# A change to a kernel

A Trainium2 kernel in raw Bass. Each change is traced through the code before it is run; then its result is given, and at the end why.

## The inputs

From the reference program:

~~~python
D_MODEL = 1024
BATCH = 1
SEQ = 512
DEPTH = 1
N_MEM = 256
CONV_CH = D_MODEL
CONV_WIDTH = 31
N_HEADS = 8
HEAD_DIM = D_MODEL // N_HEADS
ATTN_W = N_HEADS * HEAD_DIM
IDX_HEADS = 8
IDX_DIM = 64
TOPK_MAX = 256
Q_BLOCK = 128
X_HEADS = 4
X_HEAD_DIM = 128
X_W = X_HEADS * X_HEAD_DIM
D_FF = 4 * D_MODEL
EPS = 1e-6
IN_SIZES = (CONV_CH, CONV_CH, ATTN_W, ATTN_W, ATTN_W, IDX_HEADS * IDX_DIM, IDX_DIM, IDX_HEADS, D_MODEL, D_MODEL)
IN_WIDTH = sum(IN_SIZES)
ML_HEADS = 4
ML_QK = 64
ML_V = 128
ML_CONV = 4
ML_CHUNK = 64
MLA_HEADS = 8
MLA_NOPE = 64
MLA_ROPE = 32
MLA_V = 64
MLA_Q_RANK = 256
MLA_KV_RANK = 128
ROPE_THETA = 10000.0
D_FF_2 = 4 * D_MODEL
ML_WIDTH = ML_HEADS * ML_V
MLA_WIDTH = MLA_HEADS * MLA_V
MIX_WIDTH = ML_WIDTH + MLA_WIDTH
QK_COLS = 2 * ML_HEADS * ML_QK
GATE_COLS = 2 * ML_HEADS
IN_WIDTH_2 = QK_COLS + 2 * ML_WIDTH + GATE_COLS + MLA_Q_RANK + MLA_KV_RANK + MLA_ROPE
_drawn_inputs = setup_inputs
def setup_inputs(seed=0):
    out = dict(first_inputs(seed))
    for name, value in second_inputs(seed + 1).items():
        if name != "x":
            out[name + "_2"] = value
    return out
def setup_inputs(seed=0):
    import zlib
    import numpy as np
    out = dict(_drawn_inputs(seed))
    spreads = {}
    factors = {'norm_mix_g': 3.359,
     'b_gate': 8.0,
     'conv_ln_g': 5.128,
     'conv_ln_b': 5.342,
     'norm_x_g': 8.0,
     'norm_mem_g': 8.0,
     'conv_b_2': 15.195,
     'q_norm_2': 7.379,
     'kv_norm_2': 2.695,
     'norm_ffn_g': 4.187,
     'ml_head_norm_2': 7.511}
    for name, (base, spread) in spreads.items():
        noise = np.random.default_rng([zlib.crc32(name.encode()), seed]).standard_normal(out[name].shape)
        drawn = base * np.exp(spread * noise) if base else spread * noise
        out[name] = jnp.asarray(drawn.astype(out[name].dtype))
    for name, factor in factors.items():
        out[name] = (out[name] * factor).astype(out[name].dtype)
    return out
~~~

## The kernel

This version passes the check below. Parts that the changes do not touch are left out, as marked.

~~~python
from contextlib import ExitStack
import numpy as np
import concourse.bass as bass
from concourse import mybir
ALU = mybir.AluOpType
ACT = mybir.ActivationFunctionType
AX = mybir.AxisListType
F32 = mybir.dt.float32
F32R = mybir.dt.float32r
I32 = mybir.dt.int32
P = 128
D = 1024
KB = D // P
# ... lines 14 to 32 left out
MLA_V = 64
HALVES = 6
UPS = 4 * HALVES
BY_ORDER = ("L11", "S1", "S3", "S2", "L22", "L12", "S4")
SLOT = {name: n for n, name in enumerate(BY_ORDER)}
LEFT = ("L11", "L21", "L22", "L12")
SLOT["L21"] = SLOT["S1"]
M1, M5, M7, M6, M4, M2, M3 = range(7)
E1, O1, O2, T1, T3, T2, T4 = range(7)
PRODUCTS = 7
PARTS_DONE = 2 * PRODUCTS
WHOLE_STEPS = 7
def done_before(s, g):
    return (PARTS_DONE * HALVES + KB) * s + PARTS_DONE * g
def evac_before(s, g):
# ... lines 48 to 53 stand in the diff
    return (10 * HALVES + KB) * s + 10 * g
def b_at(s, j, n):
    g, p = j // 4, j // 2 % 2
    if evens_first(s, g):
        return b_before(s, g) + (2 * p + n if n <= 2 else 2 + 3 * p + n)
    return b_before(s, g) + 5 * p + n
def sum_at(s, j, n):
    g, p = j // 4, j // 2 % 2
    if evens_first(s, g):
        return 8 * (HALVES * s + g) + (p + n if n == 1 else 1 + 3 * p + n)
    return 8 * (HALVES * s + g) + 4 * p + n
RING = 4
AHEAD = 3
X_FILLED = (0, 2, 3, 5, 6, 7, 8, 9)
POOL_ADDS = (0, 2, 4)
# ... lines 69 to 71 left out
STAGES = [("V", 8), ("KI", 1), ("QI", 4), ("MK", 4), ("MV", 4), ("C", 16), ("G", 13), ("ATT", 16),
          ("GL", 3), ("AO", 8), ("CO", 8), ("MX", 8), ("QX", 4), ("OX", 4), ("FF1", 40), ("CQ", 2), ("CKV", 1),
          ("KR", 1), ("QK", 4), ("UQ", 2), ("UKV", 1), ("OA", 1), ("VM", 4), ("OM", 3), ("WO", 8), ("FF2", 40)]
CH = {}
_n = 0
for _name, _count in STAGES:
    CH[_name] = _n
    _n += _count
CHUNKS = _n
OUTS = [("V", 8), ("KI", 1), ("QI", 4), ("MK", 4), ("MV", 2), ("C", 16), ("G", 13), ("ATT", 16),
        ("GL", 3), ("AO", 8), ("CO", 8), ("MX", 8), ("QX", 4), ("OX", 8), ("FF1", 40), ("CQ", 2), ("CKV", 1),
        ("KR", 1), ("QK", 4), ("UQ", 8), ("UKV", 8), ("OA", 1), ("VM", 4), ("OM", 3), ("WO", 11), ("FF2", 44)]
# ... lines 84 to 88 left out
DVE_FROM = O["AO"]
# ... lines 90 to 126 left out
angles centred cn_hi_done cn_ready cn_scaled conv_done convact_ready cq_squared f_sq floors_done
# ... lines 128 to 136 left out
topk_step uq_out vm_rows wi_copied wi_turned x2_done x2_gained apart_hi apart_lo dn_sum dn_done dn_evac b_sum b_cast b_ready y_pool y_scaled y_written half_done half_rooted half_sums part_sq part_ssq qk_tanh post_tree post_sq first_w first_x
# ... lines 138 to 158 left out
def program(nc, stream, xT, memT, cols_in, consts_in, pos_in, out):
    with ExitStack() as ctx:
# ... lines 161 to 229 left out
        ff_t = at("ff_t", [P, 2, T], TMP0)
# ... lines 231 to 296 left out
        ps = [ctx.enter_context(nc.psum_tensor(f"bank{i}", [P, 512], F32)) for i in range(8)]
# ... lines 298 to 300 left out
        w_lo_done = sem("w_lo_done")
        chunk_done = sem("chunk_done")
        evac_act = sem("evac_act")
        evac_dve = sem("evac_dve")
# ... lines 305 to 311 left out
        sems = {n: sem(n) for n in SEMAPHORES.split()}
# ... lines 313 to 339 left out
        NAME = ("FF1", "FF2")
        def ff_chunk_at(s, j):
            return CH[NAME[s]] + j
        def ff_out_at(s, j):
            return O[NAME[s]] + j
        def up_bank(s, j):
            if s == 1 and j in (4, 5):
                return j + 2
            return ff_out_at(s, j) % RING
# ... lines 349 to 351 left out
        def _(sp):
# ... lines 353 to 366 left out
            def left(s, g, which):
                q = HALVES * s + g
                for name, last in zip(LEFT, (M1, M5, M4, M2)):
# ... lines 370 to 375 left out
                    else:
                        sp.wait_ge(chunk_done, CH["FF2"])
                    sp.dma_start(dn_raw[:, SLOT[name], :], stream[CHUNKS + 4 * q + LEFT.index(name)]
                                 ).then_inc(dn_landed[LEFT.index(name)], 16)
            with sp.Fori(1, CH["FF1"] // RING) as i:
# ... lines 381 to 385 left out
            for c in range(CH["FF1"] // RING * RING, CH["FF1"]):
                ring(c)
            left(0, 0, ("L11", "L21"))
            ring(CH["FF1"])
            left(0, 0, ("L22", "L12"))
            for c in range(CH["FF1"] + 1, CH["FF1"] + 4):
                ring(c)
            for g in range(HALVES):
                if g > 0:
                    left(0, g, LEFT)
                for j in range(4):
                    ring(CH["FF1"] + 4 * (g + 1) + j)
            for c in range(CH["FF1"] + UPS + 4, CH["FF2"] + 4):
                ring(c)
            left(1, 0, LEFT)
            for c in range(CH["FF2"] + 4, CH["FF2"] + 10):
                ring(c)
            left(1, 1, LEFT)
            for c in range(CH["FF2"] + 10, CH["FF2"] + 12):
                ring(c)
            for g in range(2, HALVES):
                left(1, g, LEFT)
                for j in range(4):
                    ring(CH["FF2"] + 4 * (g + 1) + j)
            for c in range(CH["FF2"] + UPS + 4, CHUNKS):
# ... lines 411 to 422 left out
        def _(pool):
            nc.gpsimd.memset(conv_in[:, :, 0:PAD], 0.0).then_inc(sems["pad_zeroed"], 1)
            def remainder(c, j):
                pool.wait_ge(w_hi_done, c + 1)
                nc.gpsimd.tensor_tensor(w_lo[:, j, :], w_raw[:, j, :], w_hi[:, j, :].bitcast(F32),
                                        ALU.subtract).then_inc(w_lo_done, 1)
            def late_rest(s, g):
                q = HALVES * s + g
                pool.wait_ge(sems["b_ready"], b_at(s, 4 * g + 2, 5))
                pool.wait_ge(sems["dn_sum"], 4 * q + 4)
                for name in ("S2", "L22", "L12", "S4"):
# ... lines 434 to 436 left out
                                            ).then_inc(sems["apart_lo"], 1)
            last = CH["FF2"] // RING
            mix = CH["WO"] // RING
            spare = slice(NOPE + ROPE, P)
            def first_remainder(half, done):
                t = slice(half * T, half * T + T)
                nc.gpsimd.tensor_tensor(w_lo[:, 0, t], w_raw[:, 0, t], w_hi[:, 0, t].bitcast(F32), ALU.subtract
                                        ).then_inc(done, 1)
            pool.wait_ge(sems["apart_hi"], 1)
            first_remainder(0, sems["apart_lo"])
            pool.wait_ge(w_hi_done, 1)
            first_remainder(1, w_lo_done)
            pool.wait_ge(w_lo_done, RING)
            with pool.Fori(1, CH["FF1"] // RING) as i:
                for j in range(RING):
# ... lines 452 to 461 stand in the diff
                remainder(c, c % RING)
            pool.wait_ge(sems["pv_done"], 4 * MLA_G)
            pool.wait_ge(w_lo_done, CH["CQ"] // RING * RING)
            nc.gpsimd.memset(qh[spare, :, :], 0.0).then_inc(sems["qk_rows_zeroed"], 1)
            pool.wait_ge(sems["qk_rows_zeroed"], 1)
            for c in range(CH["CQ"] // RING * RING, CH["OA"]):
                remainder(c, c % RING)
            pool.wait_ge(sems["cn_ready"], 3)
            pool.wait_ge(w_lo_done, CH["OA"])
            nc.gpsimd.memset(kh[spare, :, :], 0.0).then_inc(sems["qk_rows_zeroed"], 1)
            pool.wait_ge(sems["qk_rows_zeroed"], 2)
            for c in range(CH["OA"], CH["OM"]):
                remainder(c, c % RING)
            def second_residual(unit, steps):
# ... lines 476 to 494 left out
            for c in range(CH["OM"], CH["WO"] + 1):
                remainder(c, c % RING)
# ... lines 497 to 499 left out
            remainder(CH["WO"] + 1, 1)
# ... lines 501 to 503 left out
            remainder(CH["WO"] + 2, 2)
            ml_lo(2)
            remainder(CH["WO"] + 3, 3)
            ml_lo(3)
            with pool.Fori(mix + 1, last) as i:
                for j in range(RING):
                    remainder(RING * i + j, j)
            def post_add(h, j):
                t = slice(h * HT, h * HT + HT)
                pool.wait_ge(sems["post_scaled"], KB * h + j + 1)
                pool.wait_ge(sems["x2_done"], KB)
                nc.gpsimd.tensor_tensor(res[:, j, t], res[:, j, t], mixed[:, j, t], ALU.add
                                        ).then_inc(sems["post_added"], 1)
            remainder(CH["FF2"], 0)
            for j in range(1, KB):
                post_add(0, j)
            pool.wait_ge(w_lo_done, CH["FF2"] + 3)
# ... lines 521 to 529 stand in the diff
            for g in range(2, HALVES):
                for c in range(CH["FF2"] + 4 * g, CH["FF2"] + 4 * g + 4):
                    remainder(c, c % RING)
                late_rest(1, g)
            for c in range(CH["FF2"] + UPS, CHUNKS):
                remainder(c, c % RING)
            for h in range(2):
                t = slice(h * HT, h * HT + HT)
                for j in POOL_ADDS:
                    pool.wait_ge(sems["y_scaled"], h * KB + j + 1)
                    nc.gpsimd.tensor_tensor(y_out[:, j, t], ffy[:, j, t], res[:, j, t], ALU.add
                                            ).then_inc(sems["y_pool"], 1)
        @block.tensor
        def _(pe):
            def mm(o, l, r, start=True, stop=True):
# ... lines 545 to 549 left out
            def bank_free(o, first=None):
                if (o if first is None else first) >= DVE_FROM + RING:
                    pe.wait_ge(evac_dve, o - RING + 1 - DVE_FROM)
                elif first is not None or RING <= o <= DVE_FROM:
                    pe.wait_ge(evac_act, o - RING + 1)
            def chunk(c, slot, o, bank, hi, lo, width=T, ready=None, base=0, first=None, ks=range(KB)):
                if ks[0] == 0:
                    pe.wait_ge(w_lo_done, c + 1)
                    if o is not None:
                        bank_free(o, first)
                for k in ks:
                    if ready is not None:
# ... lines 562 to 577 left out
            def token_major(c0, o0, blocks, hi, lo, ready=None, base=0, beside=None, first=0):
                for t in range(first, RING):
                    slot = (c0 + t) % RING
                    for b in range(blocks):
                        if beside is not None:
                            beside(t, b)
                        if b == 0:
                            pe.wait_ge(w_lo_done, c0 + t + 1)
                        if t == 0:
                            bank_free(o0 + b)
                        for kk in range(2):
                            k = 2 * t + kk
                            if ready is not None and b == 0:
# ... lines 591 to 600 left out
            def stat(n, bank, parts, width=T):
                for k, (s, v, part) in enumerate(parts):
                    if s is not None:
# ... lines 604 to 606 left out
            def token_scales(squares, src, n, part=None, last=None):
                if part in (None, 0):
                    pe.wait_ge(*squares)
                    if last is not None:
                        pe.wait_ge(*last[0])
                    for tb in range(TB):
                        b = slice(tb * P, (tb + 1) * P)
                        m = mm(ps[STAT][:, tb:tb + 1], src[:, b], ones[:, 0:1], True, last is None)
                        if last is not None:
# ... lines 616 to 622 left out
            def attend(G0, n_heads, score, value, hook=None):
# ... lines 624 to 650 left out
                for n in range(n_units):
                    if n + 2 < n_units:
                        scores(n + 2)
                    if hook is not None:
# ... lines 655 to 666 left out
            def first_values():
# ... lines 668 to 673 left out
                for kk in range(2):
                    w = slice(kk * T, (kk + 1) * T)
                    pe.wait_ge(w_lo_done if kk else sems["apart_lo"], 1)
# ... lines 677 to 712 left out
            def mem_values(t, b):
                c, o = CH["MV"] + t, O["MV"] + b
                if b == 0:
                    pe.wait_ge(w_lo_done, c + 1)
# ... lines 717 to 769 left out
            pe.wait_ge(evac_act, DVE_FROM)
# ... lines 771 to 778 left out
            def xq_chunk(h, ks=range(KB)):
                if ks[0] == 0:
                    last = O["QX"] + (h - RING if h < XH - 1 else 0)
                    pe.wait_ge(evac_dve, last + 1 - DVE_FROM)
# ... lines 783 to 791 left out
            def x_score(G, qb, o):
                h = G - X_G
                pe.wait_ge(evac_dve, O["QX"] + h + 1 - DVE_FROM)
# ... lines 795 to 798 left out
            for j in range(XH):
                c = CH["OX"] + j
                pe.wait_ge(w_lo_done, c + 1)
# ... lines 802 to 813 left out
            def ff_up(s, j, ks=range(KB), ready=None, base=0):
                c, o = ff_chunk_at(s, j), ff_out_at(s, j)
                g = j // 4
                if g > 0 and ks[0] == 0 and up_bank(s, j) < RING:
                    pe.wait_ge(sems["dn_evac"], evac_before(s, min(g, HALVES) - 1) + 2 * (M4 + 1))
                chunk(c, c % RING, o if up_bank(s, j) < RING else None, up_bank(s, j), a_hi, a_lo, T, ready, base, ks=ks)
# ... lines 820 to 823 left out
                    o = ps[banks[h]][:, :]
                    for p in range(2):
                        t = slice(h * P, h * P + P)
                        xh, xl = f7_hi[:, p, x, t], f7_lo[:, p, x, t]
                        wh, wl = dn_top[n][:, p * T:p * T + T], dn_rest[:, n, p * T:p * T + T]
                        mm(o, xh, wh, p == 0, False)
                        mm(o, xh, wl, False, False)
                        m = mm(o, xl, wh, False, p == 1)
                    m.then_inc(sems["dn_done"], 1)
            def ff_down(s, g, norm=None):
                last, evac = 4 * g + 2, evac_before(s, g)
                if g > 0:
                    pe.wait_ge(sems["dn_evac"], evac_before(s, g - 1) + 2 * (M2 + 1))
                pe.wait_ge(sems["b_ready"], b_at(s, last, 1))
                product(s, g, M1, E1, (4, 5))
# ... lines 839 to 851 stand in the diff
                if norm is not None:
                    pe.wait_ge(sems["stat_root"], 9)
                product(s, g, M6, T2, (2, 3))
                pe.wait_ge(sems["dn_evac"], evac + 2 * (M7 + 1))
                product(s, g, M4, T4, (0, 1))
                pe.wait_ge(sems["dn_evac"], evac + 2 * (M1 + 1))
                pe.wait_ge(sems["b_ready"], b_at(s, last, 5))
                product(s, g, M2, O1, (4, 5))
                pe.wait_ge(sems["dn_evac"], evac + 2 * (M5 + 1))
                product(s, g, M3, O2, (6, 7))
            def turn_block(s, i):
                if i == 0:
                    pe.wait_ge(sems["dn_evac"], evac_before(s, HALVES) + WHOLE_STEPS)
                if i >= RING:
                    pe.wait_ge(sems["dn_evac"], added_at(s, i - RING))
# ... lines 867 to 870 left out
            def ff_last(s, downs):
# ... lines 872 to 876 left out
                for j in range(UPS + KB, UPS + KB + downs):
                    c, o = ff_chunk_at(s, j), ff_out_at(s, j)
# ... lines 879 to 910 left out
            for t in range(2):
                c = CH["UQ"] + t
                pe.wait_ge(w_lo_done, c + 1)
# ... lines 914 to 926 left out
            pe.wait_ge(w_lo_done, c + 1)
# ... lines 928 to 941 left out
            def turn_gates():
                pe.wait_ge(evac_dve, O["VM"] - DVE_FROM)
# ... lines 944 to 950 left out
            def values_step(tb, k):
                c, o = CH["VM"] + k // 2, O["VM"] + tb
                if tb == 0 and k % 2 == 0:
                    pe.wait_ge(w_lo_done, c + 1)
                if k == 0:
                    pe.wait_ge(evac_dve, o - DVE_FROM)
# ... lines 957 to 966 left out
            def gate_step(j, k):
                c, o = CH["OM"] + j, O["OM"] + j
                if k == 0:
                    pe.wait_ge(evac_dve, o - DVE_FROM)
# ... lines 971 to 978 left out
            def ml_step(h, st):
# ... lines 980 to 989 left out
                if 4 <= st < 4 + TB:
# ... lines 991 to 993 left out
                    if h == 0:
                        pe.wait_ge(evac_dve, O["VM"] + jb + 1 - DVE_FROM)
# ... lines 996 to 1053 left out
            pe.wait_ge(evac_dve, O["OA"] - DVE_FROM)
# ... lines 1055 to 1075 left out
            def wo_step(j, i):
                c, o, k = CH["WO"] + j, O["WO"] + j, order[i]
                if i == 0:
                    pe.wait_ge(w_lo_done, c + 1)
                    if j == 0:
                        pe.wait_ge(evac_dve, O["WO"] - DVE_FROM)
# ... lines 1082 to 1102 left out
            def wo_part(n, ks=range(KB)):
                j, a, b = WO_PARTS[n]
                c, o = CH["WO"] + j, O["WO"] + WO_WHOLE + n
                if ks[0] == 0:
                    if a == 0:
                        pe.wait_ge(w_lo_done, c + 1)
# ... lines 1109 to 1138 left out
            def up_half(j, h, k):
                c, o = CH["FF2"] + j, O["FF2"] + j
                t = slice(h * HT, h * HT + HT)
                if h == 0 and k == 0:
                    pe.wait_ge(w_lo_done, c + 1)
                    bank_free(o)
                pe.wait_ge(sems["hg_ready"], KB * (3 + h) + k + 1)
                m = three(ps[o % RING][:, t], w_slot(w_hi, c % RING, k), w_slot(w_lo, c % RING, k),
                          a_hi[:, k, t], a_lo[:, k, t], k == 0, k == KB - 1)
                if h == 1 and k == KB - 1:
                    m.then_inc(chunk_done, 1)
            for j in range(2):
                for k in range(3):
                    up_half(j, 0, k)
            for k in range(3, KB):
                up_half(0, 0, k)
                up_half(1, 0, k)
                if k == 3:
                    wo_sums(1)
            for k in range(KB):
# ... lines 1159 to 1166 stand in the diff
                mm(ps[2][:, :], ones, mixed[:, 0, :]).then_inc(sems["post_summed"], 1)
            ff_up(1, 3)
            ff_up(1, 4)
            ff_up(1, 5)
            ff_down(1, 0, norm_pre_mlp)
            ff_up(1, 6)
            ff_up(1, 7)
            ff_down(1, 1)
            for g in range(2, HALVES):
                for j in range(4 * g, 4 * g + 4):
                    ff_up(1, j)
                ff_down(1, g)
            ff_last(1, WHOLE)
            def end_part(n, ks=range(KB)):
                j, a, b = PARTS[n]
                c, o = CHUNKS - KB + j, O["FF2"] + UPS + KB + n
                if ks[0] == 0:
                    if a == 0:
                        pe.wait_ge(w_lo_done, c + 1)
# ... lines 1186 to 1220 left out
        def _(act):
# ... lines 1222 to 1228 left out
            def round_to(c):
                while rounded[0] <= min(c + AHEAD, CHUNKS - 1):
                    n = rounded[0]
                    round_chunk(n, n % RING, n // RING + 1)
                    rounded[0] += 1
            def root(n, dst, bank, scale, width=T, sums=None):
                if sums is None:
# ... lines 1236 to 1239 left out
            def empty(c, o, dst, rows=slice(0, P), width=T, row_block=None):
                if row_block is None:
# ... lines 1242 to 1245 left out
            def attend(G0, n_heads, hook=None, after=None):
# ... lines 1247 to 1268 left out
                for n in range(n_units):
                    if hook is not None:
# ... lines 1271 to 1276 left out
                    if after is not None:
# ... lines 1278 to 1343 left out
            for n in range(3 * IDX_HEADS):
# ... lines 1345 to 1348 left out
                A.activation(relu[:, n % 2, 0:(qb + 1) * P], ps[6 + n % 2][:, 0:(qb + 1) * P], ACT.Relu,
# ... lines 1350 to 1396 left out
            act.wait_ge(evac_act, DVE_FROM)
# ... lines 1398 to 1427 left out
            def residual(e, hset, i, gain, dst_hi, done, src=None, gain_g=None):
                src = res if src is None else src
                act.wait_ge(*done)
                if dst_hi is not None:
# ... lines 1432 to 1435 left out
                if gain_g is not None:
# ... lines 1437 to 1439 left out
            for j in range(KB):
                round_to(CH["MX"] + j)
                residual(0, 0, j, col("norm_x_g", j), b_hi, (evac_dve, O["MX"] + j + 1 - DVE_FROM))
# ... lines 1443 to 1449 left out
            for j in range(KB):
                round_to(CH["OX"] + j // 2)
                residual(1, 1, j, col("norm_ffn_g", j), a_hi, (evac_dve, O["OX"] + j + 1 - DVE_FROM))
            round_to(CH["FF1"])
            def top(s, g, *names):
                q = HALVES * s + g
                for name in names:
                    n = SLOT[name]
                    if name in LEFT:
                        act.wait_ge(dn_landed[LEFT.index(name)], LANDED_X + 16 * (q + 1))
                    else:
                        act.wait_ge(sems["dn_sum"], 4 * q + {"S3": 1, "S1": 2, "S2": 3, "S4": 4}[name])
                    if g > 0:
                        act.wait_ge(sems["dn_done"], done_before(s, g - 1) + 2 * (n + 1))
                    else:
# ... lines 1465 to 1470 stand in the diff
                A.activation(ff_f[:, j % 4, :], ff_t[:, j % 2, :], ACT.Square).then_inc(sems["f_sq"], 1)
            def even_casts(s, j):
                f, p = 32 * s + j, j // 2 % 2
                act.wait_ge(sems["f_sq"], f + 1)
                if j >= 4:
                    act.wait_ge(sems["dn_done"], done_before(s, j // 4))
                A.copy(f7_hi[:, p, E1, :], ff_f[:, j % 4, 0:HT]).then_inc(sems["b_cast"], 1)
                act.wait_ge(sems["b_sum"], sum_at(s, j, 1))
                A.copy(f7_hi[:, p, T1, :], t1_of(p)).then_inc(sems["b_cast"], 1)
            def odd_casts(s, j):
                f, p = 32 * s + j, j // 2 % 2
                act.wait_ge(sems["b_sum"], sum_at(s, j, 2))
                A.copy(f7_hi[:, p, T3, :], comb[:, 1, :]).then_inc(sems["b_cast"], 1)
                act.wait_ge(sems["b_sum"], sum_at(s, j, 4))
                A.copy(f7_hi[:, p, T2:T4 + 1, :], comb[:, 2:4, :]).then_inc(sems["b_cast"], 1)
                act.wait_ge(sems["f_sq"], f + 1)
                A.copy(f7_hi[:, p, O1:O2 + 1, :], ff_f[:, j % 4, :].rearrange("p (h t) -> p h t", h=2)
                       ).then_inc(sems["b_cast"], 1)
            def ff_half(s, g):
                j = 4 * g
                square_up(s, j)
                even_casts(s, j)
                top(s, g, "S2", "L22")
                square_up(s, j + 1)
                odd_casts(s, j + 1)
                top(s, g, "L12", "S4")
                square_up(s, j + 2)
                even_casts(s, j + 2)
                square_up(s, j + 3)
                odd_casts(s, j + 3)
                round_to(ff_chunk_at(s, j + 7) - AHEAD)
            def ff_last(s, last, beside=None, downs=KB):
                for j in range(UPS, UPS + KB + downs):
                    if beside is not None:
                        beside(j - UPS)
                    round_to(ff_chunk_at(s, j))
                    o, i = ff_out_at(s, j), j - UPS
                    if i < KB:
                        f = 32 * s + j
                        act.wait_ge(evac_dve, o + 1 - DVE_FROM)
                        if i >= 2:
                            act.wait_ge(sems["b_ready"], b_before(s, HALVES) + i - 1)
                        A.activation(ff_f[:, i % 2, :], ff_t[:, i % 2, :], ACT.Square).then_inc(sems["f_sq"], 1)
                        act.wait_ge(sems["f_sq"], f + 1)
                        A.copy(b_hi[:, i, :], ff_f[:, i % 2, :]).then_inc(sems["b_cast"], 1)
                    else:
                        last(i - KB, o)
            rr = slice(NOPE, NOPE + ROPE)
            def rotary(j):
                if j == 0:
                    act.wait_ge(sems["dn_done"], done_before(0, HALVES))
                    act.wait_ge(sems["gains_ready"], 2)
                    act.dma_start(posi[:, :], pos_in.to_broadcast([P, T])).then_inc(sems["late_landed"], 16)
                if j == KB + 5:
# ... lines 1525 to 1535 stand in the diff
            odd_casts(0, 1)
            square_up(0, 3)
            top(0, 0, "L22")
            odd_casts(0, 3)
            top(0, 0, "L12", "S4")
            round_to(CH["FF1"] + 7 - AHEAD)
            for g in range(1, HALVES):
                top(0, g, "L11", "S1", "S3")
                ff_half(0, g)
            ff_last(0, lambda i, o: residual(
                2, 2, i, g2g[:, i:i + 1], a_hi, (evac_dve, o + 1 - DVE_FROM), gain_g=col("norm_final_g", i)),
                rotary)
            round_to(CH["CQ"])
            root(4, rstd[:, :], STAT, 1.0 / D)
# ... lines 1550 to 1553 left out
            for i in range(3):
                act.wait_ge(evac_dve, O["CQ"] + i + 1 - DVE_FROM)
                A.activation(cq_sq[:, i, :], cq[:, i, :], ACT.Square).then_inc(sems["cq_squared"], 1)
                round_to(CH["CQ"] + 1 + i)
            act.wait_ge(evac_dve, O["KR"] + 1 - DVE_FROM)
# ... lines 1559 to 1580 left out
            def open_gate(j):
                act.wait_ge(evac_dve, (O["OA"] if j == 0 else O["OM"] + j - 1) + 1 - DVE_FROM)
# ... lines 1583 to 1692 left out
            for j in range(WO_WHOLE):
                round_to(CH["WO"] + j)
                residual(3, None, j, None, None, (evac_dve, O["WO"] + j + 1 - DVE_FROM), src=mixed)
            def wo_square(n):
                j, a, b = WO_PARTS[n]
                act.wait_ge(evac_dve, O["WO"] + WO_WHOLE + n + 1 - DVE_FROM)
# ... lines 1699 to 1722 left out
            round_to(CH["FF2"] - AHEAD)
# ... lines 1724 to 1728 left out
            round_to(CH["FF2"] + 1 - AHEAD)
# ... lines 1730 to 1736 left out
            round_to(CH["FF2"] + 2 - AHEAD)
            post_row(0, 6)
            half_root(1, 2, STAT)
            post_row(0, 7)
            for j in range(LATE_SQUARES, KB):
                post_square(0, j)
            round_to(CH["FF2"])
            for j in range(KB):
                post_row(1, j)
            top(1, 0, "L11")
            square_up(1, 0)
            square_up(1, 1)
            even_casts(1, 0)
            top(1, 0, "S1")
            round_to(CH["FF2"] + 1)
            square_up(1, 2)
# ... lines 1753 to 1767 stand in the diff
            square_up(1, 6)
            top(1, 1, "S3")
            even_casts(1, 6)
            odd_casts(1, 5)
            top(1, 1, "S2")
            square_up(1, 7)
            odd_casts(1, 7)
            top(1, 1, "L22", "L12", "S4")
            round_to(CH["FF2"] + 11 - AHEAD)
            for g in range(2, HALVES):
                top(1, g, "L11", "S1", "S3")
                ff_half(1, g)
            def end_square(n):
                j, a, b = PARTS[n]
                act.wait_ge(evac_dve, O["FF2"] + UPS + KB + n + 1 - DVE_FROM)
# ... lines 1783 to 1794 left out
        def _(dve):
# ... lines 1796 to 1814 left out
            def attend(G0, n_heads, hook=None):
# ... lines 1816 to 1836 left out
                for n in range(n_units):
# ... lines 1838 to 1842 left out
                    if hook is not None:
# ... lines 1844 to 1859 left out
            def weights_lo(c):
                j = c % RING
                dve.wait_ge(w_hi_done, c + 1)
                dve.wait_ge(w_lo_done, c)
                V.tensor_tensor(w_lo[:, j, :], w_raw[:, j, :], w_hi[:, j, :].bitcast(F32), ALU.subtract
                                ).then_inc(w_lo_done, 1)
            for k in range(KB):
                if k >= 2 and k % 2 == 0:
                    weights_lo(k // 2)
# ... lines 1869 to 1979 left out
            def tap(j, k, acc, start=None, out=None):
                u, w = conv_in[:, j, k:k + T], col("conv_w", j * TAPS + k)
                out = acc if out is None else out
# ... lines 1983 to 1985 left out
                else:
                    dve.wait_ge(sems["tap_done"], latest[j])
                    m = V.scalar_tensor_tensor(out=out, in0=u, scalar=w, in1=acc if start is None else start,
# ... lines 1989 to 2013 left out
            def ln_add(k, src):
                dve.wait_ge(sems["ln_added"], k - 1 + (KB - 1) * (src is ln_sq))
# ... lines 2016 to 2070 left out
            for j in range(KB):
# ... lines 2072 to 2074 left out
                dve.wait_ge(evac_dve, O["CO"] + j + 1 - DVE_FROM)
# ... lines 2076 to 2094 left out
            def accumulate(o, t, i, own=True):
                if own:
                    dve.wait_ge(evac_dve, o - DVE_FROM)
# ... lines 2098 to 2121 left out
            def left_sum(s, g, name):
                q = HALVES * s + g
                base = done_before(s, g - 1)
                def slot(name):
                    return dn_raw[:, SLOT[name], :]
                def landed(name):
                    dve.wait_ge(dn_landed[LEFT.index(name)], LANDED_X + 16 * (q + 1))
                if name == "S3":
                    landed("L11")
                    landed("L21")
                    if g > 0:
                        dve.wait_ge(sems["dn_done"], base + 2 * (M7 + 1))
                    ins = V.tensor_tensor(slot("S3"), slot("L11"), slot("L21"), ALU.subtract)
                elif name == "S1":
                    landed("L22")
                    dve.wait_ge(sems["dn_sum"], 4 * q + 1)
                    ins = V.tensor_tensor(slot("S1"), slot("L21"), slot("L22"), ALU.add)
                elif name == "S2":
                    if g > 0:
                        dve.wait_ge(sems["dn_done"], base + 2 * (M6 + 1))
                    dve.wait_ge(sems["dn_sum"], 4 * q + 2)
                    ins = V.tensor_tensor(slot("S2"), slot("S1"), slot("L11"), ALU.subtract)
                else:
                    landed("L12")
                    if g > 0:
                        dve.wait_ge(sems["dn_done"], base + 2 * (M3 + 1))
                    dve.wait_ge(sems["dn_sum"], 4 * q + 3)
                    ins = V.tensor_tensor(slot("S4"), slot("L12"), slot("S2"), ALU.subtract)
                ins.then_inc(sems["dn_sum"], 1)
            def early_rest(s, g, name):
                q, n = HALVES * s + g, SLOT[name]
                dve.wait_ge(sems["apart_hi"], APART + PRODUCTS * q + n + 1)
                dve.wait_ge(sems["apart_lo"], APART + PRODUCTS * q + n)
                dve.wait_ge(sems["dn_sum"], 4 * q + 3)
                V.tensor_tensor(dn_rest[:, n, :], dn_raw[:, n, :], dn_top[n].bitcast(F32), ALU.subtract
# ... lines 2157 to 2163 stand in the diff
            def even_block(s, j):
                f, p = 32 * s + j, j // 2 % 2
                block_f = ff_f[:, j % 4, :]
                dve.wait_ge(sems["f_sq"], f + 1)
                if j >= 4:
                    dve.wait_ge(sems["b_ready"], b_at(s, j - 4, 5))
                V.tensor_tensor(t1_of(p), block_f[:, HT:T], block_f[:, 0:HT], ALU.subtract
                                ).then_inc(sems["b_sum"], 1)
            def even_lo(s, j):
                p = j // 2 % 2
                dve.wait_ge(sems["b_cast"], b_at(s, j, 1))
                V.tensor_tensor(f7_lo[:, p, E1, :], ff_f[:, j % 4, 0:HT], f7_hi[:, p, E1, :].bitcast(F32), ALU.subtract
                                ).then_inc(sems["b_ready"], 1)
                dve.wait_ge(sems["b_cast"], b_at(s, j, 2))
                V.tensor_tensor(f7_lo[:, p, T1, :], t1_of(p), f7_hi[:, p, T1, :].bitcast(F32), ALU.subtract
                                ).then_inc(sems["b_ready"], 1)
            def odd_block(s, j):
                f, p = 32 * s + j, j // 2 % 2
                even_f, odd_f = ff_f[:, (j - 1) % 4, :], ff_f[:, j % 4, :]
                dve.wait_ge(sems["f_sq"], f + 1)
# ... lines 2184 to 2221 left out
            def ff_half(s, g):
                j = 4 * g
                left_sum(s, g, "S4")
                evict_up(s, j)
                early_rest(s, g, "L11")
                even_block(s, j)
                even_lo(s, j)
                early_rest(s, g, "S1")
                evict_up(s, j + 1)
                odd_block(s, j + 1)
                early_rest(s, g, "S3")
                evict_up(s, j + 2)
                even_block(s, j + 2)
                even_lo(s, j + 2)
                evict_up(s, j + 3)
                odd_block(s, j + 3)
                take_products(s, g)
            def ff_whole(s):
                top, end = slice(0, 2), slice(2, 4)
# ... lines 2241 to 2244 left out
                whole(0, ytok[:, top, low], a1[:, :, :])
# ... lines 2246 to 2248 left out
                whole(5, ytok[:, top, high], u2[:, :, :])
# ... lines 2250 to 2264 left out
            def ff_last(s, dst, last, beside=None, downs=KB):
                for j in range(UPS, UPS + KB + downs):
                    o, i = ff_out_at(s, j), j - UPS
                    if beside is not None:
                        beside(i)
                    dve.wait_ge(chunk_done, ff_chunk_at(s, j) + 1)
                    bank = ps[o % RING][:, :]
                    if i < KB:
                        f = 32 * s + j
                        dve.wait_ge(sems["f_sq"], f - 1)
                        V.scalar_tensor_tensor(out=ff_t[:, i % 2, :], in0=bank, scalar=0.0, in1=rstd[:, :],
# ... lines 2276 to 2283 left out
                    else:
                        if i == KB:
                            dve.wait_ge(sems["dn_evac"], added_at(s, KB - 1))
                        dve.wait_ge(evac_dve, o - DVE_FROM)
# ... lines 2288 to 2310 left out
                    dst, turn_off, off = ((sinT, 0.0, 0.0), (cosT, 0.25, float(np.pi / 2)))[j - KB - 1]
                    n = 2 + 6 * (j - KB - 1)
                    stepwise(V.tensor_scalar(kq, ang, 1.0 / TWO_PI, turn_off, ALU.mult, ALU.add), n + 1)
                    stepwise(V.tensor_scalar(kq, kq, ROUND, ROUND, ALU.add, ALU.subtract), n + 2)
                    src = ang
                    for i, part in enumerate((PI_HI, PI_MID, PI_LO)):
                        stepwise(V.scalar_tensor_tensor(out=dst, in0=kq, scalar=-part, in1=src, op0=ALU.mult,
                                                        op1=ALU.add), n + 3 + i)
                        src = dst
                    stepwise(V.tensor_scalar(dst, dst, off, PI_SAFE, ALU.add, ALU.min), n + 6)
                    V.tensor_scalar(dst, dst, -PI_SAFE, None, ALU.max).then_inc(sems["angles"], 1)
                if j == 2 * KB - 1:
                    dve.wait_ge(sems["sines"], 2)
                    V.tensor_scalar(sinT, sinT, con("misc", 1, SIGN_COL), None, ALU.mult
                                    ).then_inc(sems["rope_step"], 1)
# ... lines 2326 to 2345 stand in the diff
            for g in range(1, HALVES):
                left_sum(0, g, "S3")
                left_sum(0, g, "S1")
                left_sum(0, g, "S2")
                ff_half(0, g)
            ff_whole(0)
            ff_last(0, res, last_ff1, rotary)
            rt = ssq
            inverse(4, rstd[:, :])
            V.tensor_tensor(sq[:, 0, :], rstd[:, :], rstd[:, :], ALU.mult).then_inc(sems["rt_step"], 1)
            dve.wait_ge(sems["rt_step"], 1)
            dve.wait_ge(sems["stat_ready"], 6)
            V.scalar_tensor_tensor(out=sq[:, 0, :], in0=ps[5][:, :], scalar=1.0 / D, in1=sq[:, 0, :],
                                   op0=ALU.mult, op1=ALU.mult).then_inc(sems["rt_step"], 1)
            inverse(5, sq[:, 0, :])
# ... lines 2361 to 2377 left out
            def qk_tap(pair, k):
                for e, j in enumerate((pair, pair + 2)):
                    if k == 0:
                        dve.wait_ge(evac_dve, O["QK"] + j + 1 - DVE_FROM)
# ... lines 2382 to 2421 left out
            for t in range(2):
# ... lines 2423 to 2428 left out
                dve.wait_ge(evac_dve, o + 2 - DVE_FROM)
# ... lines 2430 to 2654 left out
            weights_lo(CH["FF2"] + 1)
# ... lines 2656 to 2661 left out
            post_split(0, 3)
            wo_add(4)
            post_scale(0, 6)
            post_split(0, 4)
            post_scale(0, 7)
            post_split(0, 5)
            weights_lo(CH["FF2"] + 2)
            post_split(0, 6)
            post_split(0, 7)
            half_spread(1, 2)
            post_scale(1, 0)
            post_scale(1, 1)
            for j in range(2, KB):
                post_scale(1, j)
                post_split(1, j - 2)
# ... lines 2677 to 2708 stand in the diff
            left_sum(1, 1, "S2")
            even_block(1, 4)
# ... lines 2711 to 2723 stand in the diff
                left_sum(1, g, "S3")
                left_sum(1, g, "S1")
                left_sum(1, g, "S2")
                ff_half(1, g)
                if g == 2:
                    dve.wait_ge(sems["stat_root"], 9)
                    V.reciprocal(rstd[:, :], rstd[:, :]).then_inc(sems["rstd_ready"], 1)
                    dve.wait_ge(sems["rstd_ready"], 11)
            ff_whole(1)
            def add_part(n):
                _, a, b = PARTS[n]
                if n in LAST_PART:
                    return
                dve.wait_ge(sems["part_sq"], len(WO_PARTS) + n + 1)
                if n == 0:
# ... lines 2739 to 2743 left out
            def end_out(n):
                j, a, b = PARTS[n]
                o = O["FF2"] + UPS + KB + n
# ... lines 2747 to 2750 left out
                dve.wait_ge(evac_dve, o - DVE_FROM)
# ... lines 2752 to 2923 left out
~~~

## The check

Each version is built for the chip and then run in the instruction-level simulator with its race detector on. The run must end, and the outputs must be finite and agree with the reference within bounds. A version can fail by a data race, a semaphore race, a deadlock, NaN or inf, wrong values, a read of memory that it has not written, or a refusal by the build. The simulator fills memory that was never written with NaN and refuses most reads of bytes that still belong to an earlier tile.

## Change 1, to the kernel above

~~~diff
--- before.py
+++ after.py
@@ -48,6 +48,8 @@
     return (PARTS_DONE * HALVES + WHOLE_STEPS + 1 + 2 * KB) * s + PARTS_DONE * g
 def added_at(s, i):
     return evac_before(s, HALVES) + WHOLE_STEPS + 1 + (2 - s) * (i + 1)
+def act_max(s, j):
+    return j < 4 * (s + 1)
 def evens_first(s, g):
     return g == 0 or s == 1 and g == 1
 def b_before(s, g):
@@ -452,10 +454,10 @@
                     remainder(RING * i + j, j)
             for c in range(CH["FF1"] // RING * RING, CH["FF1"] + 3):
                 remainder(c, c % RING)
-            pool.wait_ge(sems["dn_sum"], 4)
-            remainder(CH["FF1"] + 3, (CH["FF1"] + 3) % RING)
             for g in range(HALVES):
                 late_rest(0, g)
+                if g == 0:
+                    pool.wait_ge(w_lo_done, CH["FF1"] + 4)
                 for c in range(CH["FF1"] + 4 * (g + 1), CH["FF1"] + 4 * (g + 2)):
                     remainder(c, c % RING)
             for c in range(CH["FF1"] + UPS + 4, CH["CQ"] // RING * RING):
@@ -521,9 +523,8 @@
             remainder(CH["FF2"] + 3, 3)
             for j in range(1, KB):
                 post_add(1, j)
-            remainder(CH["FF2"] + 4, 0)
-            remainder(CH["FF2"] + 5, 1)
             late_rest(1, 0)
+            pool.wait_ge(w_lo_done, CH["FF2"] + 6)
             remainder(CH["FF2"] + 6, 2)
             remainder(CH["FF2"] + 7, 3)
             late_rest(1, 1)
@@ -839,13 +840,12 @@
                 if g > 0:
                     pe.wait_ge(sems["dn_evac"], evac)
                 elif s == 1:
+                    norm()
                     pe.wait_ge(evac_dve, ff_out_at(1, 6) - DVE_FROM)
                 else:
                     pe.wait_ge(sems["stat_root"], 4)
                 pe.wait_ge(sems["b_ready"], b_at(s, last, 2))
                 product(s, g, M5, T1, (6, 7))
-                if norm is not None:
-                    norm()
                 pe.wait_ge(sems["b_ready"], b_at(s, last, 3))
                 product(s, g, M7, T3, (0, 1))
                 pe.wait_ge(sems["b_ready"], b_at(s, last, 4))
@@ -1159,8 +1159,11 @@
                 if k == 1:
                     wo_scales(1)
                 up_half(2, 0, k)
-            for k in range(KB):
+            for k in range(5):
                 for j in range(3):
+                    up_half(j, 1, k)
+            for j in range(3):
+                for k in range(5, KB):
                     up_half(j, 1, k)
             def norm_pre_mlp():
                 pe.wait_ge(sems["post_tree"], 6)
@@ -1465,6 +1468,12 @@
                         act.wait_ge(chunk_done, CH[NAME[s]])
                     A.copy(dn_top[n], dn_raw[:, n, :]).then_inc(sems["apart_hi"], 1)
             def square_up(s, j):
+                if act_max(s, j):
+                    act.wait_ge(chunk_done, ff_chunk_at(s, j) + 1)
+                    if 32 * s + j >= 2:
+                        act.wait_ge(sems["f_sq"], 32 * s + j - 1)
+                    act.wait_ge(evac_dve, ff_out_at(s, j) - DVE_FROM)
+                    A.activation(ff_t[:, j % 2, :], ps[up_bank(s, j)][:, :], ACT.Relu).then_inc(evac_dve, 1)
                 act.wait_ge(evac_dve, ff_out_at(s, j) + 1 - DVE_FROM)
                 if j >= 4:
                     act.wait_ge(sems["b_ready"], b_at(s, j - 4, 5))
@@ -1525,11 +1534,13 @@
                     act.wait_ge(sems["angles"], 2)
                     A.activation(ropet[:, 1, :], ropet[:, 1, :], ACT.Sin).then_inc(sems["sines"], 1)
                     A.activation(ropet[:, 0, :], ropet[:, 0, :], ACT.Sin).then_inc(sems["sines"], 1)
-            top(0, 0, "L11", "S1", "S3")
+            top(0, 0, "L11")
             square_up(0, 0)
             even_casts(0, 0)
+            top(0, 0, "S1")
+            square_up(0, 1)
+            top(0, 0, "S3")
             root(3, rstd[:, :], 6, 1.0 / D)
-            square_up(0, 1)
             square_up(0, 2)
             even_casts(0, 2)
             top(0, 0, "S2")
@@ -1753,15 +1764,15 @@
             even_casts(1, 2)
             round_to(CH["FF2"] + 2)
             top(1, 0, "S3")
+            square_up(1, 3)
             odd_casts(1, 1)
             top(1, 0, "S2")
-            square_up(1, 3)
+            square_up(1, 4)
+            round_to(CH["FF2"] + 4)
+            square_up(1, 5)
             odd_casts(1, 3)
             root(9, rstd[:, :], 2, 1.0 / D, sums=(sems["post_summed"], 1))
             top(1, 0, "L22", "L12", "S4")
-            square_up(1, 4)
-            square_up(1, 5)
-            round_to(CH["FF2"] + 4)
             top(1, 1, "L11")
             even_casts(1, 4)
             top(1, 1, "S1")
@@ -2157,7 +2168,10 @@
                                 ).then_inc(sems["apart_lo"], 1)
             def evict_up(s, j):
                 f = 32 * s + j
+                if act_max(s, j):
+                    return
                 dve.wait_ge(chunk_done, ff_chunk_at(s, j) + 1)
+                dve.wait_ge(evac_dve, ff_out_at(s, j) - DVE_FROM)
                 if f >= 2:
                     dve.wait_ge(sems["f_sq"], f - 1)
                 V.tensor_scalar(ff_t[:, j % 2, :], ps[up_bank(s, j)][:, :], 0.0, None, ALU.max).then_inc(evac_dve, 1)
@@ -2326,20 +2340,17 @@
             dve.wait_ge(sems["gains_ready"], 2)
             left_sum(0, 0, "S3")
             left_sum(0, 0, "S1")
+            even_block(0, 0)
             left_sum(0, 0, "S2")
-            left_sum(0, 0, "S4")
-            evict_up(0, 0)
-            even_block(0, 0)
             even_lo(0, 0)
             early_rest(0, 0, "L11")
-            evict_up(0, 1)
-            evict_up(0, 2)
+            weights_lo(CH["FF1"] + 3)
+            early_rest(0, 0, "S1")
             even_block(0, 2)
             even_lo(0, 2)
-            early_rest(0, 0, "S1")
             odd_block(0, 1)
+            left_sum(0, 0, "S4")
             early_rest(0, 0, "S3")
-            evict_up(0, 3)
             odd_block(0, 3)
             take_products(0, 0)
             inverse(3, rstd[:, :])
@@ -2677,32 +2688,28 @@
             post_split(1, KB - 2)
             post_split(1, KB - 1)
             left_sum(1, 0, "S3")
-            evict_up(1, 0)
-            evict_up(1, 1)
             left_sum(1, 0, "S1")
             even_block(1, 0)
+            left_sum(1, 0, "S2")
             even_lo(1, 0)
-            evict_up(1, 2)
-            left_sum(1, 0, "S2")
+            weights_lo(CH["FF2"] + 4)
+            early_rest(1, 0, "L11")
             even_block(1, 2)
             even_lo(1, 2)
-            early_rest(1, 0, "L11")
             early_rest(1, 0, "S1")
+            weights_lo(CH["FF2"] + 5)
             odd_block(1, 1)
             early_rest(1, 0, "S3")
-            evict_up(1, 3)
             post_tree(0)
             post_tree(1)
+            left_sum(1, 0, "S4")
             odd_block(1, 3)
-            left_sum(1, 0, "S4")
-            evict_up(1, 4)
-            evict_up(1, 5)
             take(1, 0, M1, a1_part, (4, 5))
             take(1, 0, M5, a5_part, (6, 7))
             take(1, 0, M7, y22, (0, 1))
+            left_sum(1, 1, "S3")
             take(1, 0, M6, u2_part, (2, 3))
             take(1, 0, M4, y21, (0, 1))
-            left_sum(1, 1, "S3")
             take(1, 0, M2, y11, (4, 5))
             left_sum(1, 1, "S1")
             take(1, 0, M3, y12, (6, 7))
@@ -2711,13 +2718,11 @@
             even_lo(1, 4)
             early_rest(1, 1, "L11")
             early_rest(1, 1, "S1")
-            evict_up(1, 6)
             early_rest(1, 1, "S3")
             even_block(1, 6)
             even_lo(1, 6)
             odd_block(1, 5)
             left_sum(1, 1, "S4")
-            evict_up(1, 7)
             odd_block(1, 7)
             take_products(1, 1)
             for g in range(2, HALVES):
~~~

### Trace

1. The hunks, in order.
 - `act_max(s, j)`: true for j < 4 at s=0, j < 8 at s=1.
 - Pool, FF1: drops the `dn_sum` wait and the remainder of FF1+3; adds a wait `w_lo_done >= FF1+4` after `late_rest(0, 0)`.
 - Pool, FF2: drops the remainders of FF2+4 and FF2+5; adds a wait `w_lo_done >= FF2+6`.
 - PE `ff_down`: `norm()` (bank 2) goes ahead of the `evac_dve` wait.
 - PE `up_half`: the second-half k=5..7 run chunk by chunk.
 - ACT `square_up`: takes over Relu from PSUM into `ff_t`, incrementing `evac_dve`.
 - ACT order for (0,0), (1,0), (1,1): tops and squares move.
 - DVE `evict_up`: returns early for ACT's blocks, otherwise waits `evac_dve`.
 - DVE order, s=0 and s=1: `weights_lo` added for FF1+3, FF2+4, FF2+5; `left_sum` and `even_block` move.

2. Does `evac_dve` become a semaphore race with two incrementing engines? From OUTS, O["AO"]=67, O["FF1"]=103, O["FF2"]=186. ACT for (0,0) first waits `evac_dve >= 36`, which takes every earlier DVE increment, and makes 37. (0,1) waits 37, through (0,3), which makes 40. DVE's (0,4) waits 107-67=40. In s=1, (1,0) waits 119 and (1,7) makes 127; DVE's (1,8) waits 194-67=127. Blocks 24 onward follow DVE evictions. The increments form one chain, so each value has one meaning.

3. Is `ff_t` safe? (0,2) on ACT rewrites half 0 after `f_sq >= 1`; (0,4) on DVE waits `f_sq >= 3`, hence Square(0,2) and its Relu are finished. (1,0) waits `f_sq >= 31`, the last s=0 user of half 0 (s=0 makes 24+8=32 squares). Each Square waits `evac_dve >= o + 1 - DVE_FROM`, so ACT's own write is complete. Earlier TMP0 tenants are left out; `chunk_done` at FF1+1 or FF2+1 puts PE behind the operands made by earlier DVE work. An fp32 ScalarE read of PSUM with an SBUF output is legal by the Trainium skill's PSUM page.

4. Is `w_lo_done` ordered? Pool makes FF1+3 after its third chunk. DVE's `weights_lo(FF1+3)` waits `w_lo_done >= FF1+3` and `w_hi_done >= FF1+4`; `round_to(CH["FF1"])` with AHEAD=3 rounds through FF1+3. It makes FF1+4, for which Pool waits. For FF2, Pool's remainder FF2+3 makes FF2+4, DVE makes FF2+5 and FF2+6, then Pool resumes. A single order again.

5. Deadlock at s=0? DVE: S3, S1, `even_block(0, 0)` (needs `f_sq >= 1`), S2, `even_lo`, L11 rest, `weights_lo`, S1 rest, `even_block(0, 2)`. ACT: top L11 needs only its DMA; square 0; casts, whose `b_sum` DVE supplies; top S1 needs `dn_sum >= 2`, already made; square 1; top S3; root; square 2. `early_rest` wants `dn_sum >= 3`: S2 precedes it. S4 comes before `odd_block(0, 3)`, and Pool's `late_rest` wants `dn_sum >= 4` and `b_at(0,2,5)=10`, reached after `odd_block(0, 3)`. That block needs square 3, hence FF1+3, which DVE has already made. The PE order for the first s=0 ups is left out: an interleave of all four chunks would stall square 0 behind `weights_lo(FF1+3)`. No printed line shows such an interleave.

6. Deadlock at s=1? `weights_lo(FF2+4)` needs `w_hi_done >= FF2+5`: `round_to(FF2+1)` comes after top S1 and casts of 0, both fed by DVE steps already passed. `weights_lo(FF2+5)` needs `round_to(FF2+2)`, after `even_casts(1, 2)`, fed by `even_block(1, 2)` ahead of it. Then ACT squares 3 and casts odd 1; DVE runs `odd_block(1, 1)`, making `b_ready` b_at(1,0,5)=7 within the step. Square 4 waits that value; chunk FF2+4 runs on PE before `ff_down(1, 0)`. Square 5 waits the same value 7. `odd_casts(1, 3)` precedes root 9, so DVE's `odd_block(1, 3)` is not behind the norm. No cycle.

7. Are the `ff_f` slots safe for squares moved up? (1,4) rewrites slot 0, (1,5) slot 1. Their last readers are `odd_block(1, 1)` and `odd_casts(1, 1)`; `b_ready` 7 covers both.

8. Does the moved norm overwrite a live bank? It writes `ps[2]` ahead of the wait for blocks through (1,5). 186 % 4 = 2, so (1,0) is in bank 2, (1,1) in 3, (1,2) in 0, (1,3) in 1, (1,4) in 6 and (1,5) in 7. Product M1 ahead of it waits `b_at(1,2,1)`, the third `b_ready` of the half, which means (1,2) has been squared; ACT evacuated (1,0) before that. Bank 2 is free, and `post_tree >= 6` covers `mixed`. M5 in banks 6 and 7 still waits 192-67=125, after (1,4) and (1,5).

9. Do later products overwrite ACT-read banks? M7 in banks 0,1 waits the eighth `b_ready`, from `odd_block(1, 3)`, after (1,3). M6 in 2,3 waits `stat_root` 9, so root 9's read of bank 2 is over. Up (1,6) in bank 0 waits `dn_evac` through M4, plus `evac_dve` for (1,2). For half 1, M7 waits the eighth value of that half, after (1,7). The bank collisions the PSUM page warns of are excluded by these waits.

10. `left_sum(1, 1, "S3")` now stands before the take of M6. It needs L11 and L21 landed, and M7 done. SP's rings through FF2+9 need remainders through FF2+5, already made. PE issues M7 before M6 and needs nothing from M6's take for it. Its `dn_sum` step follows S4 of half 0. `early_rest(1, 1, "S3")` waits top S3, behind ACT's square 6; chunk FF2+6 needs Pool after `late_rest(1, 0)`, and DVE takes already passed. Square 7 follows `odd_casts(1, 5)`, supplied by `odd_block(1, 5)`. These close.

11. `up_half`: each k still waits its own `hg_ready`; k=0 still starts and k=7 still stops; `chunk_done` rises for j=0, 1, 2 in order. Only the accumulation interleave across separate banks changes.

12. The riskiest new access is norm's write to bank 2 ahead of the evacuation wait; `pe.wait_ge(sems["b_ready"], b_at(s, last, 1))` closes it, with (1,0) the only block there. What remains is the unprinted PE order at s=0 and the earlier tenants of TMP0. The forecast is a pass.

Verdict before the run: it passes the check (chance of passing: 77 in 100).

### Result

The version passed the check. It also gave the right result on a Trainium2 chip.

## Why change 1 passed

A near version deadlocked:

~~~text
DeadlockException: Deadlock detected!
simulate(): machine quiescent with 46 timeline(s) still parked — deadlock:
  core 0 I-10960: parked on SemWait { wait: SyncWait { sync_type: semaphore, id: 240, ant_name: Some("b_sum"), wait_mode: sem_ge_imm, wait_value: Some(50), wait_reg: None }, receive_overhead_ns: 8 }
  core 0 I-15484: parked on SemWait { wait: SyncWait { sync_type: semaphore, id: 237, ant_name: Some("dn_sum"), wait_mode: sem_ge_imm, wait_value: Some(27), wait_reg: None }, receive_overhead_ns: 7 }
[cut]
~~~

From that version to this one:

~~~diff
--- before.py
+++ after.py
@@ -2691,4 +2691,5 @@
             left_sum(1, 0, "S1")
             even_block(1, 0)
+            left_sum(1, 0, "S2")
             even_lo(1, 0)
             weights_lo(CH["FF2"] + 4)
@@ -2696,5 +2697,4 @@
             even_block(1, 2)
             even_lo(1, 2)
-            left_sum(1, 0, "S2")
             early_rest(1, 0, "S1")
             weights_lo(CH["FF2"] + 5)
~~~

The easiest place to break is DVE's opening of the second feed-forward. `early_rest` waits `dve.wait_ge(sems["dn_sum"], 4 * q + 3)`. For s=1, g=0, q is 6, so it needs 27. S3, S1, S2 and S4 raise `dn_sum` to 25, 26, 27 and 28, so `left_sum(1, 0, "S2")` must precede the first `early_rest(1, 0, "L11")`. In this version S2 stands just after `even_block(1, 0)`, ahead of `even_lo(1, 0)`, `weights_lo(CH["FF2"] + 4)` and that call.

The near version put S2 after `even_lo(1, 2)`. DVE then met `early_rest(1, 0, "L11")` first and waited for a step that stood later in its own queue; the Trainium skill's PSUM page calls VectorE's queue strict FIFO. The message shows `dn_sum` parked at 27, likely that wait.

The other wait fits too: `b_sum` at 50 is `sum_at(1, 2, 1)` = 48 + 2, which `even_casts(1, 2)` needs from `even_block(1, 2)`. That block also stands behind the parked `early_rest`, so ACT likely stops there. The deciding rule comes from the code: a wait must not precede its only increment on the same queue.

S4 can stay late because `early_rest` needs only 27; the waits for 28 are in Pool's `late_rest` and in ACT's `top(1, 0, "L22", "L12", "S4")`.

The trace in hindsight. The forecast was right. One statement is false: step 5 says that top L11 "needs only its DMA", but for g=0 `top` also waits `act.wait_ge(chunk_done, CH[NAME[s]])`. That wait is for the chunks before FF1, so it did no harm. The deciding check was made in step 5 only for s=0: "`early_rest` wants `dn_sum >= 3`: S2 precedes it". Step 6, on s=1, followed `w_hi_done`, `b_ready` and the squares but never set `dn_sum >= 27` against S2's place, which is where the near version stopped. So the pass rested on an unchecked spot that happens to hold. Step 5 left the unprinted PE order at s=0 open, and step 3 the earlier tenants of TMP0. The passing run shows that no deadlock arose from the first and that the simulator's race detector found nothing in the second. Step 10's ring counts lean on a left-out `ring`.

To carry over. When in-order engine work is reordered around a counting semaphore, recount for each repeated section which instruction supplies every wait on that engine's own queue, and check that it stands earlier; a check of one section does not cover its twin.
